# A change to a kernel

A Trainium2 kernel in raw Bass. Each change is traced through the code before it is run; then its result is given, and at the end why.

## The inputs

From the reference program:

~~~python
D_MODEL = 1024
BATCH = 1
SEQ = 1024
DEPTH = 2
DEC_BATCH = 8
DEC_SEQ = 4
PAST_LEN = 2048
PAGE_SIZE = 128
N_A_LAYERS = DEPTH // 2
N_B_LAYERS = DEPTH - N_A_LAYERS
HEAD_DIM = 64
HEADS_PER_GROUP = 4
DIL_GROUPS = ((128, 1), (512, 4), (2048, 16))
N_GROUPS = len(DIL_GROUPS)
N_HEADS = HEADS_PER_GROUP * N_GROUPS
ATT_WIDTH = N_HEADS * HEAD_DIM
PAD_MULT = math.lcm(*[w for w, _ in DIL_GROUPS])
N_BUCKETS = 32
MAX_DISTANCE = 2048
CONV_A_WIDTH = 31
D_FF = 2816
CONV_F_WIDTH = 3
N_MOD = 6
EPS = 1e-6
LN_EPS = 1e-5
NEG_INF = -1e30
kernel_name = 'yoco_conformer_dilated_attn_step'
_drawn_inputs = setup_inputs
def setup_inputs(seed: int = 0) -> dict:
    key = jax.random.key(seed)
    keys = iter(jax.random.split(key, 64))
    f32 = jnp.float32
    def nrm(shape, scale):
        return jax.random.normal(next(keys), shape, f32) * scale
    D = D_MODEL
    buf_w = [min(w, PAST_LEN) for w, _ in DIL_GROUPS]
    return {
        'x_prompt': nrm((BATCH, SEQ, D), 1.0),
        'x_sample': nrm((DEC_BATCH, DEC_SEQ, D), 1.0),
        'cache_kv_w128': nrm((DEC_BATCH, buf_w[0], 2, HEADS_PER_GROUP, HEAD_DIM), 1.0),
        'cache_kv_w512': nrm((DEC_BATCH, buf_w[1], 2, HEADS_PER_GROUP, HEAD_DIM), 1.0),
        'cache_kv_w2048': nrm((DEC_BATCH, buf_w[2], 2, HEADS_PER_GROUP, HEAD_DIM), 1.0),
        'state_conv_a': nrm((N_A_LAYERS, DEC_BATCH, CONV_A_WIDTH - 1, D), 0.5),
        'state_conv_ffn': nrm((DEPTH, DEC_BATCH, CONV_F_WIDTH - 1, 2 * D_FF), 1.0),
        'c_prompt': nrm((BATCH, D), 1.0),
        'c_sample': nrm((DEC_BATCH, D), 1.0),
        'w_mod': nrm((DEPTH, D, N_MOD * D), 0.5 * D ** -0.5),
        'b_mod': nrm((DEPTH, N_MOD * D), 0.02),
        'norm_mix': 1.0 + nrm((DEPTH, D), 0.05),
        'norm_ffn': 1.0 + nrm((DEPTH, D), 0.05),
        'a_w1': nrm((N_A_LAYERS, D, 2 * D), D ** -0.5),
        'a_b1': nrm((N_A_LAYERS, 2 * D), 0.02),
        'a_dw': nrm((N_A_LAYERS, CONV_A_WIDTH, D), CONV_A_WIDTH ** -0.5),
        'a_dwb': nrm((N_A_LAYERS, D), 0.02),
        'a_ln_g': 1.0 + nrm((N_A_LAYERS, D), 0.05),
        'a_ln_b': nrm((N_A_LAYERS, D), 0.02),
        'a_w2': nrm((N_A_LAYERS, D, D), D ** -0.5),
        'a_b2': nrm((N_A_LAYERS, D), 0.02),
        'w_mod_kv': nrm((D, 2 * D), 0.5 * D ** -0.5),
        'b_mod_kv': nrm((2 * D,), 0.02),
        'norm_kv': 1.0 + nrm((D,), 0.05),
        'w_kv': nrm((D, 2 * ATT_WIDTH), D ** -0.5),
        'w_q': nrm((N_B_LAYERS, D, ATT_WIDTH), D ** -0.5),
        'w_o': nrm((N_B_LAYERS, ATT_WIDTH, D), ATT_WIDTH ** -0.5),
        'rel_bias': nrm((N_BUCKETS, N_HEADS), 0.5),
        'f_wup': nrm((DEPTH, D, 2 * D_FF), D ** -0.5),
        'f_cw': nrm((DEPTH, CONV_F_WIDTH, 2 * D_FF), CONV_F_WIDTH ** -0.5),
        'f_cb': nrm((DEPTH, 2 * D_FF), 0.02),
        'f_wdown': nrm((DEPTH, D_FF, D), D_FF ** -0.5),
        'norm_f': 1.0 + nrm((D,), 0.05),
    }
def setup_inputs(seed=0):
    import zlib
    import numpy as np
    out = dict(_drawn_inputs(seed))
    spreads = {}
    factors = {'a_b1': 2.779,
     'a_dwb': 7.661,
     'a_ln_g': 5.22,
     'a_ln_b': 8.0,
     'a_b2': 8.0,
     'rel_bias': 5.342,
     'f_cb': 7.571}
    for name, (base, spread) in spreads.items():
        noise = np.random.default_rng([zlib.crc32(name.encode()), seed]).standard_normal(out[name].shape)
        drawn = base * np.exp(spread * noise) if base else spread * noise
        out[name] = __import__('jax').numpy.asarray(drawn.astype(out[name].dtype))
    for name, factor in factors.items():
        out[name] = (out[name] * factor).astype(out[name].dtype)
    return out
~~~

## The kernel

This version passes the check below. Parts that the changes do not touch are left out, as marked.

~~~python
from contextlib import ExitStack
import numpy as np
import concourse.bass as bass
from concourse import mybir
F = mybir.dt.float32
R = mybir.dt.float32r
ALU = mybir.AluOpType
ACT = mybir.ActivationFunctionType
AX = mybir.AxisListType.X
P = 128
D = 1024
KD = D // P
TP = 1024
NS, TS_ = 8, 4
TSAM = NS * TS_
T = TP + TSAM
NC = 3
CW = T // NC
DFF = 2816
NJ = DFF // P
# ... lines 21 to 27 left out
DIL = (1, 4, 16)
EPS, LN_EPS = 1e-6, 1e-5
NEG = -1e30
UNIT = 1024
A0, A1, D0, D1 = range(4)
UC = TP + 6 * NS
UL = UC + 6
FL = HA + TP + (HA + TS_) * NS
FS = HA + TP
FSEG = HA + TS_
# ... lines 38 to 50 left out
for _name, _uses, _raw in (
        ("w1", (8, 8, 0, 0), 0), ("w2", (2, 2, 2, 2), 0),
        ("ffn0", (21, 21, 12, 12), 0), ("kv", (3, 3, 3, 3), 0), ("q", (2, 2, 1, 1), 0),
        ("att", (9, 9, 9, 9), 1), ("wo", (2, 2, 2, 2), 0), ("ffn1", (21, 21, 12, 12), 0)):
    PHASES[_name] = (FIRST, tuple(LAND), tuple(SPLIT))
    for _s in range(4):
        LAND[_s] += _uses[_s]
        SPLIT[_s] += 0 if _raw else _uses[_s]
# ... lines 59 to 64 stand in the diff
        enter = ctx.enter_context
        enter(nc.sbuf_tensor("arena", [P, ARENA // 4], F))
        start = nc.sbuf_base - ARENA
        def at(name, shape, dt, off):
            return nc.alloc_sbuf_tensor_at(name, shape, dt, offset=start + off, align_bytes=8)
        o = 0
        x = at("x", [P, KD, T], F, o); o += KD * T * 4
        o_h = o
        h_hi = at("h_hi", [P, KD, T], R, o_h)
        h_lo = at("h_lo", [P, KD, T], R, o_h + KD * T * 4)
        o += 2 * KD * T * 4
        o_split = o
        w_hi = [at(f"w_hi{s}", [P, UNIT], R, o + 8192 * s) for s in range(4)]
        w_lo = [at(f"w_lo{s}", [P, UNIT], R, o + 8192 * s + 4096) for s in range(4)]
# ... lines 79 to 100 left out
        o_m = o
        full = [at(f"full{i}", [P, FL], F, o_m + 5312 * i) for i in range(2)]
        mu = at("mu", [P, T], F, o_m)
        ysq = at("ysq", [P, T], F, o_m + 4224)
        hist = at("hist", [P, 2 * NJ, 16], F, o_m)
        ostate = at("ostate", [P, 2 * NJ, 18], F, o_m + 2816)
        cwb = at("cwb", [P, 2 * NJ, 4], F, o_m + 5984)
        acc = at("acc", [P, T], F, o_m + 6720)
        vst = [at(f"vst{i}", [P, 4, P], F, o_m + 2048 * i) for i in range(4)]
        o += 10960
        mod = at("mod", [P, NMOD, 9], F, o); o += NMOD * 9 * 4
        prm = at("prm", [P, P_END], F, o); o += P_END * 4
        o_c = o
        cact = at("cact", [P, KD, 32], F, o_c + 1024)
# ... lines 115 to 121 stand in the diff
        tsam = at("tsam", [P, KD, TSAM], F, o_c)
        ysmp = at("ysmp", [P, TS_, NS], F, o); o += 128
# ... lines 124 to 132 left out
        kt = at("kt", [P, 6, T], F, o_h)
        v_sb = [at(f"v{g}", [P, 8, 256], F, o_h + 25344 + 8192 * g) for g in range(3)]
        lg = [at(f"logits{i}", [P, 2, 2, 256], F, o_h + 49920 + 4096 * i) for i in range(4)]
        stat = at("stat", [P, 3, 6, 2, 8], F, o_h + 66304)
        rsum = at("rsum", [P, 6, 2, 8], F, o_c + 1024)
        qt = at("qt", [P, 6, T], F, o_f)
# ... lines 139 to 151 stand in the diff
        s_sb = at("s_sb", [P, 384], F, o_m + 4096)
        sn_sb = at("sn_sb", [TSAM, 384], F, o_m + 5632)
        bsam = at("bsam", [P, 3, 160], F, o_m + 7168)
        lsam = at("lsam", [P, 3, 160], F, o_h + 49920 + 12288)
# ... lines 156 to 161 left out
        bank = [enter(nc.psum_tensor(f"bank{i}", [P, 512], F)) for i in range(8)]
# ... lines 163 to 181 left out
        def fetch(e, ph, s, n, k, first=False):
# ... lines 183 to 185 left out
            src = ins["ws"][n] if isinstance(n, int) else ins["ws"][bass.ds(n, 1)].rearrange("o p n -> p (o n)")
            e.dma_start(w_raw[s][:, :], src).then_inc(landed[s], 16)
# ... lines 188 to 191 left out
        def put_hi(e, ph, s, k, first=False):
# ... lines 193 to 195 left out
            e.tensor_copy(w_hi[s][:, :], w_raw[s][:, :]).then_inc(hi_done[s], 1)
        def put_lo(e, ph, s, k):
            e.wait_ge(hi_done[s], n_split(ph, s, k) + 1)
            e.tensor_tensor(w_lo[s][:, :], w_raw[s][:, :], w_hi[s][:, :].bitcast(F), ALU.subtract).then_inc(split[s], 1)
        def put(e, ph, s, k, first=False):
            put_hi(e, ph, s, k, first)
            put_lo(e, ph, s, k)
        def product(e, ph, s, k, b, job, hi, lo, nk=KD):
# ... lines 204 to 212 left out
        def product_pair(e, ph, job, a_n, first=False):
# ... lines 214 to 217 left out
            for kk in range(KD):
                for q, (w, a) in enumerate(((w_hi, h_hi), (w_lo, h_hi), (w_hi, h_lo))):
                    if q == 0:
                        e.wait_ge(h_hi_done, 8 * a_n + kk + 1)
                    elif q == 2:
                        e.wait_ge(h_ready[kk % 2], 4 * a_n + kk // 2 + 1)
# ... lines 224 to 230 left out
        def mod_fetch(e, g):
            for u in range(4):
# ... lines 233 to 235 left out
                src = ins["wm"][n] if isinstance(n, int) else ins["wm"][bass.ds(n, 1)].rearrange("o p n -> p (o n)")
                e.dma_start(w_mod[u][:, :], src).then_inc(mod_in[u], 16)
# ... lines 238 to 255 left out
        def take_rows(e, g, par):
# ... lines 257 to 259 left out
            nc.scalar.copy(mod_rows[par][:, :], bank[6][:, :]).then_inc(rows_taken, 1)
        def take_columns(e, g):
            e.wait_ge(turned, g + 1)
            for i in range(4):
                q = 4 * g + i
                qs = slice(q, q + 1) if isinstance(q, int) else bass.ds(q, 1)
                last = nc.scalar.activation(mod[:, qs, :].rearrange("p o n -> p (o n)"), bank[7][:, 9 * i:9 * i + 9],
                                            ACT.Identity, bias=prm[:, qs])
            last.then_inc(mod_done, 1)
# ... lines 269 to 303 left out
        def act_wide(e, rs, dst):
            e.wait_ge(wide, rs + 1)
            for b, w in ((0, 512), (1, 512), (2, TSAM)):
                last = nc.scalar.copy(dst[:, 512 * b:512 * b + w], bank[b][:, 0:w])
            last.then_inc(wide_sb, 1)
# ... lines 309 to 311 left out
        def dve_inverse_root(e, ch, r, rs, eps):
            e.wait_ge(col_sum, rs + 1)
            e.tensor_scalar(cols[:, 0, :], bank[6][:, 0:9], 1.0 / D, eps, ALU.mult, ALU.add).then_inc(col_val, 1)
# ... lines 315 to 319 left out
            e.tensor_tensor(cols[:, 4, :], cols[:, 1, :], cols[:, 3, :], ALU.mult).then_inc(col_inv, 1)
        def act_square(e, r, k, src, buf, need):
# ... lines 322 to 324 left out
            nc.scalar.activation(buf[k % 2][:, :], src[:, k, :], ACT.Square).then_inc(sq_done, 1)
        def dve_add_square(e, r, k, buf, into):
# ... lines 327 to 329 left out
            else:
                e.wait_ge(sq_added, 8 * r + k)
                e.tensor_tensor(into[:, :], into[:, :], buf[k % 2][:, :], ALU.add).then_inc(sq_added, 1)
# ... lines 333 to 340 left out
        def dve_ada(e, ch, a, q_shift, buf):
            nb = len(buf)
            for k in range(KD):
                if k >= nb:
                    e.wait_ge(h_ready[k % 2], 4 * a + (k - nb) // 2 + 1)
                e.tensor_tensor(buf[k % nb][:, 0:TP], x[:, k, 0:TP], rstd[:, 0:TP], ALU.mult).then_inc(h_pre, 1)
# ... lines 347 to 355 left out
        def act_ada(e, a, q_shift, buf):
            nb = len(buf)
            for k in range(KD):
# ... lines 359 to 363 left out
                nc.scalar.copy(h_hi[:, k, :], buf[k % nb][:, :]).then_inc(h_hi_done, 1)
# ... lines 365 to 383 left out
        def dve_result(e, ch, need, tbuf, gates, xm):
# ... lines 385 to 387 left out
            e.tensor_tensor(xm, xm, tbuf[:, :], ALU.add).then_inc(x_final, 1)
# ... lines 389 to 456 left out
        b_in = [sem(f"bias_in{i}") for i in range(4)]
        att_used = [sem(f"att_used{s}") for s in range(4)]
# ... lines 459 to 468 stand in the diff
            return a[:, 0:TP].rearrange("p (r i) -> p r i", r=d)[:, :, lo // d:hi // d]
        def as_residues(a, g):
            return a.rearrange("p (i r) -> p r i", r=DIL[g])
        def turned_half(copy, n, hp):
            u, q = n // 4, n % 4
            src, dst = bank[4 + hp], pt[n % 2][:, hp, :]
            if u % 3 < 2:
                lo = 0 if PREV[u % 3][2 * q] else P
# ... lines 477 to 488 stand in the diff
            e.dma_start(cact[:, :, 0:10], ins["ct"]).then_inc(params[0], 16)
            e.dma_start(prm[:, :], ins["prm"]).then_inc(params[1], 16)
            e.dma_start(ident[:, :], ins["ident"]).then_inc(params[2], 16)
# ... lines 492 to 494 left out
            for g in range(1, 4):
                mod_fetch(e, g)
                if g == 1:
                    for s in (A0, A1):
# ... lines 499 to 656 left out
        def _(e):
# ... lines 658 to 661 left out
            def set_taps(m):
                if m >= 2:
                    e.wait_ge(part_sum, m - 1)
                e.tensor_tensor(cwd[m % 2][:, :, :], ident[:, P:P + 32].unsqueeze(1).to_broadcast([P, NT, 32]),
                                prm[:, P_CW + NT * m:P_CW + NT * m + NT].unsqueeze(2).to_broadcast([P, NT, 32]),
                                ALU.mult).then_inc(taps_set, 1)
            def conv_sum(m):
# ... lines 669 to 672 left out
                e.tensor_tensor(ysum[:, :], ysum[:, :], ycv[:, m, :], ALU.add).then_inc(conv_done, 1)
# ... lines 674 to 693 left out
            for s in (A0, A1):
                put(e, "kv", s, 0)
            pool_lo(e, 3, ada_bufs)
            for s in (D0, D1):
                put(e, "kv", s, 0)
            for k in (1, 2):
                for s in range(4):
                    put(e, "kv", s, k)
            for s in (A0, A1):
                put(e, "q", s, 0)
# ... lines 704 to 722 stand in the diff
        def act_ffn(e, l, q_gate, after_last):
            ph, ff, jb, xb = f"ffn{l}", FF[l], JB[f"ffn{l}"], XB[f"ffn{l}"]
# ... lines 725 to 758 left out
            def z_hi_part(j, zi, f):
# ... lines 760 to 763 left out
                nc.scalar.copy(z_hi[zi][:, TP:T].rearrange("p (n t) -> p n t", t=TS_), cv_sam(cv[1])).then_inc(ff["zh"], 1)
# ... lines 765 to 776 left out
            with e.Fori(1, NG) as f:
# ... lines 778 to 780 left out
                if l == 0:
                    e.wait_ge(mod_used[3], f + NMG)
                    e.wait_ge(turned, f + NMG - 1)
                    nc.scalar.copy(mod_rowsf[:, :], bank[6][:, :]).then_inc(rows_taken, 1)
# ... lines 785 to 797 left out
        def act_attention(e):
            def exps(n):
                u, q = n // 4, n % 4
                e.wait_ge(at_["nm"], n + 1)
                for hp in range(2):
                    for i in range(2):
                        b = 2 * q + i
                        lo = 0 if PREV[u % 3][b] else P
                        last = nc.scalar.activation(lg[n % 4][:, hp, i, lo:256], lg[n % 4][:, hp, i, lo:256], ACT.Exp,
                                                    bias=stat[:, 1, u, hp, b:b + 1], accum_out=stat[:, 2, u, hp, b:b + 1])
                last.then_inc(at_["exp"], 1)
            def turned_away(n):
                e.wait_ge(at_["t_done"], TURN[n] + 1)
                if n >= 2:
                    e.wait_ge(at_["pv"], n - 1)
                turned_half(nc.scalar.copy, n, 0).then_inc(at_["t_act"], 1)
# ... lines 814 to 833 stand in the diff
            nc.scalar.activation(lsam[:, :, :], lsam[:, :, :], ACT.Exp, bias=cols[:, 1, 0:1], accum_out=cols[:, 2, 0:1]
                                 ).then_inc(handoff, 1)
            for n in range(NQ):
                turned_away(n)
                if n + 2 < NQ:
                    exps(n + 2)
                if n == 12:
# ... lines 841 to 856 stand in the diff
            nc.scalar.activation(cact[:, :, 0:10], cact[:, :, 0:10], ACT.Silu).then_inc(c_sem, 1)
            for k in range(KD):
# ... lines 859 to 868 left out
            def act_hi(s, k):
                e.wait_ge(used[s], n_split("w1", s, k))
                e.wait_ge(landed[s], 16 * n_land("w1", s, k) + 16)
                nc.scalar.copy(w_hi[s][:, :], w_raw[s][:, :]).then_inc(hi_done[s], 1)
            def part_away(m):
# ... lines 874 to 876 left out
                for hf in range(2):
                    last = nc.scalar.copy(part[:, 512 * hf:512 * hf + 512], bank[hf][:, :])
                last.then_inc(part_out, 1)
            for m in range(KD):
# ... lines 881 to 883 left out
                for c in range(NC):
                    last = nc.scalar.activation(sg[:, c * CW:(c + 1) * CW], bank[c][:, 0:CW], ACT.Sigmoid,
                                                bias=col(P_B1G, m))
                last.then_inc(job_free[0], 1)
# ... lines 888 to 909 left out
            for k in range(KD):
# ... lines 911 to 916 left out
                nc.scalar.copy(h_hi[:, k, :], (mu, ysq)[k % 2][:, :]).then_inc(h_hi_done, 1)
# ... lines 918 to 957 left out
        def dve_ffn(e, l, q_gate, r):
            ph, ff, jb, xb = f"ffn{l}", FF[l], JB[f"ffn{l}"], XB[f"ffn{l}"]
            def convs(j, ch):
                cb = j if isinstance(j, int) else None
                for w in range(2):
                    c0 = j + NJ * w
# ... lines 964 to 967 left out
                    e.scalar_tensor_tensor(cv[w][:, :], u[w][:, 2:2 + UC], cwb[:, cs, 2:3].rearrange("p o n -> p (o n)"),
                                           cv[w][:, :], ALU.mult, ALU.add).then_inc(ff["conv"][w], 1)
                e.wait_ge(ff["silu"], j + 1)
                e.wait_ge(ff["conv"][1], j + 1)
                e.tensor_tensor(cv[1][:, :], cv[0][:, :], cv[1][:, :], ALU.mult).then_inc(ff["mul"], 1)
# ... lines 973 to 992 left out
        def dve_attention(e):
# ... lines 994 to 999 left out
            def logits(n):
# ... lines 1001 to 1003 left out
                if n >= 4:
                    e.wait_ge(at_["t_done"], TURN[n - 4] + 1)
                e.wait_ge(at_["s_done"], n + 1)
                for hp in range(2):
                    for i in range(2):
                        b = 2 * q + i
                        lo = 0 if PREV[u % 3][b] else P
                        last = e.tensor_tensor_reduce(
                            lg[n % 4][:, hp, i, lo:256], bank[2 * (n % 2) + hp][:, i * 256 + lo:i * 256 + 256],
                            btab[:, u % 4, hp, lo:256], 1.0, NEG, ALU.add, ALU.max, stat[:, 0, u, hp, b:b + 1])
                last.then_inc(at_["s_free"], 1)
                e.wait_ge(at_["s_free"], n + 1)
                e.tensor_scalar(stat[:, 1, u, :, 2 * q:2 * q + 2], stat[:, 0, u, :, 2 * q:2 * q + 2], -1.0, None,
                                ALU.mult).then_inc(at_["nm"], 1)
            def normalise(n):
                u, q = n // 4, n % 4
                e.wait_ge(at_["rs"], n + 1)
                for hp in range(2):
                    for i in range(2):
                        b = 2 * q + i
                        lo = 0 if PREV[u % 3][b] else P
                        last = e.tensor_scalar(lg[n % 4][:, hp, i, lo:256], lg[n % 4][:, hp, i, lo:256],
                                               rsum[:, u, hp, b:b + 1], None, ALU.mult)
                last.then_inc(at_["norm"], 1)
            def inverse_sums(n):
                u, q = n // 4, n % 4
                e.wait_ge(at_["exp"], n + 1)
                e.reciprocal(rsum[:, u, :, 2 * q:2 * q + 2], stat[:, 2, u, :, 2 * q:2 * q + 2]).then_inc(at_["rs"], 1)
            def turned_away(n):
                e.wait_ge(at_["t_done"], TURN[n] + 1)
                if n >= 2:
                    e.wait_ge(at_["pv"], n - 1)
                turned_half(e.tensor_copy, n, 1).then_inc(at_["t_dve"], 1)
            def values_away(n):
                u, hb = n // 4, n % 4 // 2
                g, j = u % 3, u // 3
                e.wait_ge(at_["pv"], n + 1)
                d, src, dst = DIL[g], bank[6][:, :], orows[j][g]
                if d == 1:
                    last = e.tensor_copy(dst[:, 512 * hb:512 * hb + 512], src)
                else:
                    last = e.tensor_copy(as_residues(dst[:, :], g)[:, d // 2 * hb:d // 2 * (hb + 1), :],
# ... lines 1046 to 1081 stand in the diff
                    e.tensor_tensor(o_lo[:, 2 * gg + j, 0:TP], orows[j][gg][:, :], o_hi[:, 2 * gg + j, 0:TP].bitcast(F),
                                    ALU.subtract).then_inc(at_["o_ready"], 1)
            def samples_out():
# ... lines 1085 to 1088 left out
                e.tensor_copy(o_hi[:, :, TP:T], osam[:, :, :]).then_inc(at_["o_ready"], 1)
                e.wait_ge(at_["o_ready"], 4)
                e.tensor_tensor(o_lo[:, :, TP:T], osam[:, :, :], o_hi[:, :, TP:T].bitcast(F), ALU.subtract
                                ).then_inc(at_["o_ready"], 1)
# ... lines 1093 to 1099 left out
            for g in range(3):
                last = e.tensor_tensor_reduce(lsam[:, g, :], bank[5][:, 160 * g:160 * g + 160], bsam[:, g, :], 1.0, NEG,
# ... lines 1102 to 1104 left out
            e.tensor_scalar(cols[:, 1, 0:1], cols[:, 0, 3:4], -1.0, None, ALU.mult).then_inc(handoff, 1)
# ... lines 1106 to 1108 left out
            ch(e.reciprocal(cols[:, 3, 0:1], cols[:, 2, 0:1]))
            e.tensor_scalar(lsam[:, :, :], lsam[:, :, :], cols[:, 3, 0:1], None, ALU.mult).then_inc(handoff, 1)
# ... lines 1111 to 1113 left out
            for n in range(NQ):
                turned_away(n)
                if n + 1 < NQ:
                    inverse_sums(n + 1)
# ... lines 1118 to 1145 stand in the diff
            ch = Chain(e, dve)
            e.memset(cact[:, :, 10:32], 0.0)
# ... lines 1148 to 1160 left out
            def add_part(m):
                e.wait_ge(part_out, m + 1)
                e.wait_ge(conv_half[0], 9 * m + 9)
                e.tensor_tensor(ycv[:, m, 0:TP], ycv[:, m, 0:TP], part[:, :], ALU.add).then_inc(conv_all, 1)
            assert NV == 15
            for m in range(KD):
# ... lines 1167 to 1169 left out
                e.wait_ge(used[A1], n_split("w1", A1, m) + 1)
# ... lines 1171 to 1175 left out
                rows = fb[:, FS:FL].rearrange("p (n r) -> p n r", r=FSEG)
# ... lines 1177 to 1182 left out
                for w in range(NV):
                    tap = prm[:, P_DW + m * CA + w:P_DW + m * CA + w + 1]
                    dst = (y[:, 0:TP], odd[:, :])[w % 2]
                    if w == 0:
                        last = e.tensor_scalar(dst, fb[:, 0:TP], tap, col(P_DWB, m), ALU.mult, ALU.add)
                    elif w == 1:
                        last = e.tensor_scalar(dst, fb[:, 1:1 + TP], tap, None, ALU.mult)
                    else:
                        e.wait_ge(conv_half[w % 2], (9, 7)[w % 2] * m + w // 2)
                        last = e.scalar_tensor_tensor(dst, fb[:, w:w + TP], tap, dst, ALU.mult, ALU.add)
                    last.then_inc(conv_half[w % 2], 1)
                    if m > 0 and w == 8:
                        add_part(m - 1)
                    if w >= 10 and w < 14:
                        t = w - 10
                        e.tensor_tensor(prod[:, t, :, :], rows[:, :, t:t + CA],
                                        prm[:, P_DW + m * CA:P_DW + m * CA + CA].unsqueeze(1).to_broadcast([P, NS, CA]),
                                        ALU.mult).then_inc(smp_part, 1)
                e.wait_ge(smp_part, 5 * m + 4)
                e.tensor_reduce(ysmp[:, :, :], prod[:, :, :, :], AX, ALU.add).then_inc(smp_part, 1)
                e.wait_ge(conv_half[0], 9 * m + 8)
                e.wait_ge(conv_half[1], 7 * m + 7)
                e.tensor_tensor(y[:, 0:TP], y[:, 0:TP], odd[:, :], ALU.add).then_inc(conv_half[0], 1)
                e.wait_ge(smp_part, 5 * m + 5)
                e.tensor_scalar(y[:, TP:T].rearrange("p (n t) -> p t n", t=TS_), ysmp[:, :, :], col(P_DWB, m), None,
                                ALU.add).then_inc(conv_smp, 1)
            add_part(KD - 1)
            e.wait_ge(col_sum, 2)
            e.tensor_scalar(cols[:, 0, :], bank[6][:, 0:9], 1.0 / D, None, ALU.mult).then_inc(mean_col, 1)
# ... lines 1212 to 1216 left out
            for k in range(KD):
                e.tensor_tensor(ycv[:, k, :], ycv[:, k, :], mu[:, :], ALU.subtract).then_inc(centred, 1)
# ... lines 1219 to 1223 left out
            for k in range(KD):
                e.wait_ge(centred, 8)
                e.tensor_tensor(ycv[:, k, :], ycv[:, k, :], rstd[:, :], ALU.mult).then_inc(h_pre, 1)
# ... lines 1227 to 1247 left out
            for n in range(18):
# ... lines 1249 to 1251 left out
                if n % 3 < 2:
                    last = e.tensor_copy(vst[n % 4][:, :, :].rearrange("p b n -> p (b n)"), bank[6 + n % 2][:, :])
                else:
                    last = e.tensor_copy(vst[n % 4][0:TSAM, 0, :], bank[6 + n % 2][0:TSAM, 0:P])
                last.then_inc(v_free[n % 2], 1)
# ... lines 1257 to 1274 left out
        def pe_ffn(e, l, a):
# ... lines 1276 to 1279 left out
            def down(f, job):
                e.wait_ge(split[D0], n_split(ph, D0, f) + 2)
                e.wait_ge(split[D1], n_split(ph, D1, f) + 2)
                def half(m, zi):
# ... lines 1284 to 1336 left out
        def pe_attention(e):
# ... lines 1338 to 1360 left out
            def scores(n):
# ... lines 1362 to 1365 left out
                for i in range(2):
                    b = 2 * q + i
                    pv = PREV[g][b]
# ... lines 1369 to 1374 left out
            def turn(n):
                u, q = n // 4, n % 4
                e.wait_ge(at_["norm"], n + 1)
                if n:
                    for a in ("t_act", "t_dve"):
                        e.wait_ge(at_[a], TURN[n])
# ... lines 1381 to 1386 left out
                mm.then_inc(at_["t_done"], 1)
            def values(n):
                u, q = n // 4, n % 4
                g, j = u % 3, u // 3
                for a in ("t_act", "t_dve"):
                    e.wait_ge(at_[a], TURN[n] + 1)
                if n >= 2 and q % 2 == 0:
                    e.wait_ge(at_["o_free"], n // 2)
                for i in range(2):
                    b = 2 * q + i
                    halves = (0, 1) if PREV[g][b] else (1,)
                    for half in halves:
                        cc = (i * 2 + half) * P
                        for hp in range(2):
                            h = 2 * j + hp
                            mm = e.matmul(bank[6][64 * hp:64 * hp + 64, (b % 4) * P:(b % 4 + 1) * P],
# ... lines 1403 to 1416 stand in the diff
                e.wait_ge(landed[s], 16 * (n_land("att", s, k) + 1))
                m = n - 18
                for pr in range(2):
                    if m < 16:
                        g, q0 = 1 + m // 8, TS_ * (m % 8)
                        for t in range(TS_):
                            cc = ((2 * g + pr) * TSAM + q0 + t) * 2
                            mm = e.matmul(bank[7][:, cc:cc + 2], w_raw[s][:, t * 256 + pr * P:t * 256 + pr * P + P],
                                          pc[:, cc:cc + 2], start=False, stop=(m == 17), skip_group_check=True)
# ... lines 1426 to 1439 left out
            for g in range(3):
                e.transpose(bank[4][:, P * g:P * g + P], lsam[:, g, 0:P], eye)
                mm = e.transpose(bank[5][0:TSAM, P * g:P * g + P], lsam[:, g, P:160], eye)
# ... lines 1443 to 1445 left out
            for c in range(6):
                e.matmul(bank[7][:, 64 * c:64 * c + 64], vn[:, P * c:P * c + P], pn[:, 64 * c:64 * c + 64],
                         start=(c == 0), stop=False, skip_group_check=True)
            for n in range(NQ):
                turn(n)
                if n + 2 < NQ:
                    scores(n + 2)
                if n % 4 == 0 and n < 12:
                    for a in ((1,), (4,), (5, 6))[n // 4]:
                        e.wait_ge(att_in[a], 16)
# ... lines 1456 to 1465 stand in the diff
            e.wait_ge(consts, 1)
            e.wait_ge(c_sem, 1)
# ... lines 1468 to 1531 left out
            def turn_values(c):
                e.wait_ge(job_free[c % 2], JB["k"] + (c + 6) // 2 + 1)
                for part in range(3):
# ... lines 1535 to 1539 left out
                    else:
                        for b in range(4):
                            t0 = (4 * part + b) * P
                            mm = e.transpose(bank[6 + n % 2][:, b * P:(b + 1) * P], kst[c % 2][:, t0:t0 + P], eye)
# ... lines 1544 to 1547 left out
                if c > 6:
                    turn_values(c - 7)
            turn_values(5)
# ... lines 1551 to 1572 stand in the diff
            keep_busy(e, 18)
            pe_sum(e, 5, acc, (sq_added, 40))
# ... lines 1575 to 1636 left out
def cache_units(caches):
    units = []
    for kv in range(2):
# ... lines 1640 to 1648 left out
        for n4 in range(2):
            cc = c[4 * n4:4 * n4 + 4]
            if kv == 0:
                units.append(cc.reshape(4, P, 2, P).transpose(3, 0, 2, 1).reshape(P, UNIT))
# ... lines 1653 to 1658 stand in the diff
    c = np.concatenate([i["c_prompt"], i["c_sample"], np.zeros((1, D), np.float32)], axis=0)
    prm = [chunks(i["b_mod"][0]), chunks(i["b_mod_kv"]), chunks(i["b_mod"][1]), chunks(i["norm_mix"][0]),
# ... lines 1661 to 1665 left out
    cwb = np.stack([np.stack([*i["f_cw"][l].reshape(3, 2 * NJ, P), i["f_cb"][l].reshape(2 * NJ, P)]) for l in range(2)])
    rel = np.concatenate([i["rel_bias"], np.full((1, 12), NEG, np.float32)], axis=0)
# ... lines 1668 to 1671 left out
    bias_s = np.stack([np.concatenate([
        np.stack([rel[at_s[g], 4 * g + 2 * j + hp] for hp in range(2)], axis=1).reshape(64, 160)
        for j in range(2)]) for g in range(3)], axis=1)
    caches = [i["cache_kv_w128"], i["cache_kv_w512"], i["cache_kv_w2048"]]
    d = {
# ... lines 1677 to 1680 left out
        "ct": c.reshape(10, KD, P).transpose(2, 1, 0),
        "prm": np.concatenate(prm, axis=1),
# ... lines 1683 to 1689 stand in the diff
        "kvs0": (NS, (SPAN - TS_) * 512), "kvs1": (NS, (4 * SPAN - TS_) * 512), "kvs2": (NS, (16 * SPAN - TS_) * 512),
        "kvz": (4, P, UNIT)}
def assemble(o):
# ... lines 1693 to 1696 left out
    for g, d in enumerate(DIL):
# ... lines 1698 to 1715 left out
def kernel(**inputs):
# ... lines 1717 to 1720 left out
    ins = {k: nc.dram_tensor(f"in_{k}", a.shape, F, kind="ExternalInput").ap() for k, a in d.items()}
# ... lines 1722 to 1725 left out
~~~

## The check

Each version is built for the chip and then run in the instruction-level simulator with its race detector on. The run must end, and the outputs must be finite and agree with the reference within bounds. A version can fail by a data race, a semaphore race, a deadlock, NaN or inf, wrong values, a read of memory that it has not written, or a refusal by the build. The simulator fills memory that was never written with NaN and refuses most reads of bytes that still belong to an earlier tile.

## Change 1, to the kernel above

~~~diff
--- before.py
+++ after.py
@@ -59,6 +59,11 @@
     FIRST += 0 if _raw else sum(_uses)
 N_ATT = 36
 NMG = 18
+I_B4 = P + 32
+I_B16 = I_B4 + P + 3
+I_M4 = I_B16 + P + 14
+I_M16 = I_M4 + 4
+I_END = I_M16 + 8
 ARENA = 228160
 def program(nc, ins, outs):
     with ExitStack() as ctx:
@@ -115,7 +120,7 @@
         o = o_c + 2048
         gain = at("gain", [P, KD, 9], F, o); o += 288
         b2g = at("b2g", [P, KD], F, o); o += 32
-        ident = at("ident", [P, P + 32], F, o); o += 640
+        ident = at("ident", [P, I_END], F, o); o += -(-I_END * 4 // 32) * 32
         eye = ident[:, 0:P]
         ones = at("ones", [P, 2], F, o); o += 32
         cols = at("cols", [P, 6, 9], F, o); o += 224
@@ -139,13 +144,12 @@
         btab = at("btab", [P, 4, 2, 256], F, o_f + 25344)
         o_hi = at("o_hi", [P, 6, T], R, o_h)
         o_lo = at("o_lo", [P, 6, T], R, o_f)
-        lse = [at(f"lse{g}", [P, TP], F, o_split + 4096 * g) for g in range(3)]
-        top = at("top", [P, TP], F, o_split + 12288)
-        rz = at("rz", [P, TP], F, o_split + 16384)
         orow = [at(f"orow{g}", [P, TP], F, o_split + 20480 + 4096 * g) for g in range(3)]
-        o_v = o_h + 25344
-        mix = [(lse, top, rz), ([at(f"lse_b{g}", [P, TP], F, o_v + 4096 * g) for g in range(3)],
-                                at("top_b", [P, TP], F, o_v + 12288), at("rz_b", [P, TP], F, o_v + 16384))]
+        mk4 = at("mk4", [P, 2, 8, 4], F, o_m + 4096)
+        mk16 = at("mk16", [P, 2, 8, 8], F, o_m + 4352)
+        nat = at("nat", [P, 3, 16], F, o_m + 4864)
+        ntop = at("ntop", [P, 16], F, o_m + 5056)
+        nrz = at("nrz", [P, 16], F, o_m + 5120)
         pt = [at(f"pt{i}", [P, 2, 512], F, (o_m, o_e)[i]) for i in range(2)]
         orows = [orow, [at(f"orow_b{g}", [P, TP], F, (o_e + 4096, o_e + 8192, o_h + 49920)[g]) for g in range(3)]]
         assert o_e + 12288 <= ARENA
@@ -459,10 +463,10 @@
         handoff = sem("sample_handoff")
         at_ = {x: sem(f"att_{x}") for x in (
             "s_done", "s_free", "nm", "exp", "rs", "norm", "t_done", "t_act", "t_dve", "pv", "o_free", "ln", "lse",
-            "sub", "e", "w", "z", "hi", "o_ready", "chain")}
+            "sub", "e", "w", "nat", "hi", "o_ready", "chain")}
         NQ = 24
-        TURN = [n + min(max(n - 14, 0), 3) for n in range(NQ)]
-        SPREAD = [15, 17, 19, 27, 28, 29]
+        TURN = [n + min(max(n - 17, 0), 3) for n in range(NQ)]
+        SPREAD = [18, 20, 22, 27, 28, 29]
         PREV = [[b > 0 for b in range(8)], [b % 2 == 1 for b in range(8)], [False] * 8]
         def branch_view(a, g, lo, hi):
             d = DIL[g]
@@ -477,12 +481,8 @@
                 return copy(dst[:, lo:512], src[:, lo:512])
             return copy(dst.rearrange("p (b k) -> p b k", b=2)[:, :, P:256],
                         src[:, :].rearrange("p (b k) -> p b k", b=2)[:, :, P:256])
-        def spread_half(copy, j, gg, hb):
-            d, rows, src = DIL[gg], mix[j][0][gg], bank[4 + hb]
-            if d == 1:
-                return copy(rows[:, 512 * hb:512 * hb + 512], src[:, :])
-            return copy(as_residues(rows[:, :], gg)[:, d // 2 * hb:d // 2 * (hb + 1), :],
-                        src[:, :].rearrange("p (r i) -> p r i", r=d // 2))
+        def spread_bank(j, gg, hb):
+            return (6 if (j, gg) == (1, 1) else 4) + hb
         block = enter(nc.Block())
         @block.sync
         def _(e):
@@ -704,19 +704,10 @@
             pool_lo(e, 4, tmp)
             for c in range(2, 6):
                 put(e, "q", c % 4, c // 4)
-            def weigh(j):
-                e.wait_ge(at_["o_free"], 6 * j + 6)
-                for gg in range(3):
-                    e.wait_ge(at_["e"], 3 * j + gg + 1)
-                    e.tensor_tensor(orows[j][gg][:, :], orows[j][gg][:, :], mix[j][0][gg][:, :], ALU.mult
-                                    ).then_inc(at_["w"], 1)
-            weigh(0)
             e.wait_ge(at_["o_ready"], 3)
-            for s in range(4):
-                put(e, "wo", s, 0)
-            weigh(1)
-            for s in range(4):
-                put(e, "wo", s, 1)
+            for k in range(2):
+                for s in range(4):
+                    put(e, "wo", s, k)
             pool_ffn_first(e, 1)
             pool_lo(e, 5, ada_bufs)
             pool_ffn(e, 1)
@@ -814,20 +805,13 @@
             def logs(j):
                 e.wait_ge(at_["rs"], 12 * j + 12)
                 nc.scalar.activation(stat[:, 2, 3 * j:3 * j + 3], stat[:, 2, 3 * j:3 * j + 3], ACT.Ln).then_inc(at_["ln"], 1)
-            def spread_away(j, gg):
-                e.wait_ge(at_["t_done"], SPREAD[3 * j + gg] + 1)
-                if j == 1:
-                    e.wait_ge(at_["pv"], NQ)
-                spread_half(nc.scalar.copy, j, gg, 0).then_inc(at_["t_act"], 1)
             def weights(j):
-                lse = mix[j][0]
-                for gg in range(3):
-                    e.wait_ge(at_["sub"], 3 * j + gg + 1)
-                    nc.scalar.activation(lse[gg][:, :], lse[gg][:, :], ACT.Exp).then_inc(at_["e"], 1)
-            def outputs(j):
-                for gg in range(3):
-                    e.wait_ge(at_["z"], 3 * j + gg + 1)
-                    nc.scalar.copy(o_hi[:, 2 * gg + j, 0:TP], orows[j][gg][:, :]).then_inc(at_["hi"], 1)
+                e.wait_ge(at_["sub"], j + 1)
+                nc.scalar.activation(nat[:, :, :], nat[:, :, :], ACT.Exp).then_inc(at_["e"], 1)
+            def output(j, gg):
+                for a in ("t_act", "t_dve"):
+                    e.wait_ge(at_[a], SPREAD[3 * j + gg] + 1)
+                nc.scalar.copy(o_hi[:, 2 * gg + j, 0:TP], orows[j][gg][:, :]).then_inc(at_["hi"], 1)
             exps(0)
             exps(1)
             e.wait_ge(handoff, 5)
@@ -841,16 +825,13 @@
                     logs(0)
                 if n == 22:
                     logs(1)
-                if 14 <= n < 17:
-                    spread_away(0, n - 14)
-                if n == 19:
+                if n == 15:
                     weights(0)
-                if n == 21:
-                    outputs(0)
+                if 18 <= n < 21:
+                    output(0, n - 18)
+            weights(1)
             for gg in range(3):
-                spread_away(1, gg)
-            weights(1)
-            outputs(1)
+                output(1, gg)
         @block.scalar
         def _(e):
             e.wait_ge(params[0], 16)
@@ -1046,36 +1027,34 @@
                                          src.rearrange("p (r i) -> p r i", r=d // 2))
                 last.then_inc(at_["o_free"], 1)
             def lse_sum(j):
+                lse = stat[:, 2, 3 * j:3 * j + 3]
                 e.wait_ge(at_["ln"], j + 1)
-                e.tensor_tensor(stat[:, 2, 3 * j:3 * j + 3], stat[:, 2, 3 * j:3 * j + 3], stat[:, 0, 3 * j:3 * j + 3],
-                                ALU.add).then_inc(at_["lse"], 1)
-            def spread_away(j, gg):
+                ch(e.tensor_tensor(lse, lse, stat[:, 0, 3 * j:3 * j + 3], ALU.add))
+                for g, mk, m0, w in ((1, mk4, I_M4, 4), (2, mk16, I_M16, 8)):
+                    last = e.tensor_tensor(mk.rearrange("p h b k -> p (h b) k"),
+                                           stat[:, 2, 3 * j + g].rearrange("p h b -> p (h b)").unsqueeze(2)
+                                           .to_broadcast([P, 16, w]),
+                                           ident[:, m0:m0 + w].unsqueeze(1).to_broadcast([P, 16, w]), ALU.mult)
+                last.then_inc(at_["lse"], 1)
+            def relative(j):
+                e.tensor_copy(nat[:, 0, :], stat[:, 2, 3 * j].rearrange("p h b -> p (h b)"))
+                e.wait_ge(at_["nat"], j + 1)
+                ch(e.tensor_copy(nat[:, 1:3, :].rearrange("p g c -> p (g c)"), bank[7][:, 384 + 32 * j:416 + 32 * j]))
+                ch(e.tensor_reduce(ntop[:, :], nat.rearrange("p g c -> p c g"), AX, ALU.max))
+                e.tensor_tensor(nat[:, :, :], nat[:, :, :], ntop[:, :].unsqueeze(1).to_broadcast([P, 3, 16]), ALU.subtract
+                                ).then_inc(at_["sub"], 1)
+            def weights(j):
+                e.wait_ge(at_["e"], j + 1)
+                ch(e.tensor_reduce(nrz[:, :], nat.rearrange("p g c -> p c g"), AX, ALU.add))
+                ch(e.reciprocal(nrz[:, :], nrz[:, :]))
+                e.tensor_tensor(nat[:, :, :], nat[:, :, :], nrz[:, :].unsqueeze(1).to_broadcast([P, 3, 16]), ALU.mult
+                                ).then_inc(at_["w"], 1)
+            def weigh(j, gg):
                 e.wait_ge(at_["t_done"], SPREAD[3 * j + gg] + 1)
-                if j == 1:
-                    e.wait_ge(at_["pv"], NQ)
-                spread_half(e.tensor_copy, j, gg, 1).then_inc(at_["t_dve"], 1)
-            def weights(j):
-                lse, top, _ = mix[j]
-                for a in ("t_act", "t_dve"):
-                    e.wait_ge(at_[a], SPREAD[3 * j + 1] + 1)
-                ch(e.tensor_tensor(top[:, :], lse[0][:, :], lse[1][:, :], ALU.max))
-                for a in ("t_act", "t_dve"):
-                    e.wait_ge(at_[a], SPREAD[3 * j + 2] + 1)
-                ch(e.tensor_tensor(top[:, :], top[:, :], lse[2][:, :], ALU.max))
-                for gg in range(3):
-                    e.tensor_tensor(lse[gg][:, :], lse[gg][:, :], top[:, :], ALU.subtract).then_inc(at_["sub"], 1)
-            def weight_sum(j):
-                lse, _, rz = mix[j]
-                e.wait_ge(at_["e"], 3 * j + 2)
-                ch(e.tensor_tensor(rz[:, :], lse[0][:, :], lse[1][:, :], ALU.add))
-                e.wait_ge(at_["e"], 3 * j + 3)
-                ch(e.tensor_tensor(rz[:, :], rz[:, :], lse[2][:, :], ALU.add))
-                ch(e.reciprocal(rz[:, :], rz[:, :]))
-            def outputs(j):
-                rz = mix[j][2]
-                for gg in range(3):
-                    e.wait_ge(at_["w"], 3 * j + gg + 1)
-                    e.tensor_tensor(orows[j][gg][:, :], orows[j][gg][:, :], rz[:, :], ALU.mult).then_inc(at_["z"], 1)
+                e.wait_ge(at_["o_free"], 6 * j + 6)
+                for hb, a in ((0, "t_act"), (1, "t_dve")):
+                    half = orows[j][gg][:, 512 * hb:512 * hb + 512]
+                    e.tensor_tensor(half, half, bank[spread_bank(j, gg, hb)][:, :], ALU.mult).then_inc(at_[a], 1)
             def outputs_lo(j):
                 for gg in range(3):
                     e.wait_ge(at_["hi"], 3 * j + gg + 1)
@@ -1118,28 +1097,26 @@
                     normalise(n + 1)
                 if n + 2 < NQ:
                     logits(n + 2)
-                if n % 2 == 1:
+                if n % 2 == 1 and n < NQ - 1:
                     values_away(n)
                 if n == 13:
                     lse_sum(0)
-                if 14 <= n < 17:
-                    spread_away(0, n - 14)
-                if n == 18:
+                if n == 14:
+                    relative(0)
+                if n == 16:
                     weights(0)
-                if n == 19:
-                    weight_sum(0)
-                if n == 20:
-                    outputs(0)
+                if 17 <= n < 20:
+                    weigh(0, n - 17)
                 if n == 21:
                     outputs_lo(0)
                     samples_out()
-                if n == 22:
+                if n == 23:
                     lse_sum(1)
+            values_away(NQ - 1)
+            relative(1)
+            weights(1)
             for gg in range(3):
-                spread_away(1, gg)
-            weights(1)
-            weight_sum(1)
-            outputs(1)
+                weigh(1, gg)
             outputs_lo(1)
         @block.vector
         def _(e):
@@ -1403,14 +1380,29 @@
                                           v_sb[g][:, b - 1 + half, 64 * h:64 * h + 64], pt[n % 2][:, hp, cc:cc + P],
                                           start=(half == halves[0]), stop=(half == 1))
                 mm.then_inc(at_["pv"], 1)
+            def natural(j):
+                e.wait_ge(at_["lse"], j + 1)
+                c0 = 384 + 32 * j
+                for r in range(4):
+                    e.matmul(bank[7][:, c0:c0 + 16], ident[:, I_B4 + 3 - r:I_B4 + 3 - r + P],
+                             mk4[:, :, 2 * r:2 * r + 2, :].rearrange("p h b k -> p h (b k)"),
+                             start=False, stop=(r == 3), skip_group_check=True)
+                for b in range(8):
+                    mm = e.matmul(bank[7][:, c0 + 16:c0 + 32], ident[:, I_B16 + 14 - 2 * b:I_B16 + 14 - 2 * b + P],
+                                  mk16[:, :, b, :], start=False, stop=(b == 7), skip_group_check=True)
+                mm.then_inc(at_["nat"], 1)
             def spread(j, gg):
-                e.wait_ge(at_["lse"], j + 1)
-                for a in ("t_act", "t_dve"):
-                    e.wait_ge(at_[a], SPREAD[3 * j + gg])
+                e.wait_ge(at_["w"], j + 1)
+                if (j, gg) == (1, 1):
+                    e.wait_ge(at_["o_free"], 12)
+                    e.wait_ge(at_["o_ready"], 5)
+                else:
+                    for a in ("t_act", "t_dve"):
+                        e.wait_ge(at_[a], SPREAD[3 * j + gg] - (gg == 2 and j == 1))
                 for b in range(8):
                     for hp in range(2):
-                        mm = e.matmul(bank[4 + b // 4][64 * hp:64 * hp + 64, b % 4 * P:b % 4 * P + P],
-                                      stat[:, 2, 3 * j + gg, hp, b:b + 1].to_broadcast([P, 64]), eye, start=True, stop=True)
+                        mm = e.matmul(bank[spread_bank(j, gg, b // 4)][64 * hp:64 * hp + 64, b % 4 * P:b % 4 * P + P],
+                                      nat[:, gg, 8 * hp + b:8 * hp + b + 1].to_broadcast([P, 64]), eye, start=True, stop=True)
                 mm.then_inc(at_["t_done"], 1)
             def sample_values(n):
                 s, k = n % 4, n // 4
@@ -1456,10 +1448,12 @@
                 if 1 <= n < 19:
                     sample_values(17 + n)
                 values(n)
-                if 14 <= n < 17:
-                    spread(0, n - 14)
-            for gg in range(3):
-                spread(1, gg)
+                if n == 14:
+                    natural(0)
+                if 17 <= n < 20:
+                    spread(0, n - 17)
+            natural(1)
+            return spread
         @block.tensor
         def _(e):
             e.wait_ge(params[2], 16)
@@ -1551,22 +1545,30 @@
             product_pair(e, "q", JB["q"], 4)
             for c in range(2, 6):
                 product(e, "q", c % 4, c // 4, c % 2, JB["q"] + c // 2, h_hi, h_lo)
-            pe_attention(e)
+            spread = pe_attention(e)
+            def out_part(s, kk):
+                for q, (w, a) in enumerate(((w_hi, o_hi), (w_hi, o_lo), (w_lo, o_hi))):
+                    for c in range(NC):
+                        mm = e.matmul(bank[3 * s + c][:, 0:CW], w[s][:, kk * P:(kk + 1) * P],
+                                      a[:, kk, c * CW:(c + 1) * CW], start=(kk == 0 and q == 0),
+                                      stop=(kk == 5 and q == 2))
+                return mm
+            e.wait_ge(at_["o_ready"], 5)
             for s in (A0, A1):
                 e.wait_ge(split[s], n_split("wo", s, 0) + 1)
                 e.wait_ge(job_free[s], JB["wo"])
-            for a in ("t_act", "t_dve"):
-                e.wait_ge(at_[a], SPREAD[5] + 1)
-            for pair in range(2):
-                e.wait_ge(at_["o_ready"], 5 if pair == 0 else 8)
+                if s == A1:
+                    for gg in range(3):
+                        spread(1, gg)
+                    for a in ("t_act", "t_dve"):
+                        e.wait_ge(at_[a], SPREAD[5] + 1)
+                for kk in (0, 2, 4):
+                    out_part(s, kk)
+            for gg in range(3):
+                e.wait_ge(at_["o_ready"], 6 + gg)
                 for s in (A0, A1):
-                    for kk in (pair, 2 + pair, 4 + pair):
-                        for q, (w, a) in enumerate(((w_hi, o_hi), (w_hi, o_lo), (w_lo, o_hi))):
-                            for c in range(NC):
-                                mm = e.matmul(bank[3 * s + c][:, 0:CW], w[s][:, kk * P:(kk + 1) * P],
-                                              a[:, kk, c * CW:(c + 1) * CW], start=(kk == 0 and q == 0),
-                                              stop=(kk == 5 and q == 2))
-                    if pair == 1:
+                    mm = out_part(s, 2 * gg + 1)
+                    if gg == 2:
                         mm.then_inc(used[s], 1)
             for m in range(2, KD):
                 product(e, "wo", m % 4, m // 4, m % 2, JB["wo"] + m // 2, o_hi, o_lo, nk=6)
@@ -1653,6 +1655,10 @@
             else:
                 units.append(cc.transpose(1, 0, 2).reshape(P, UNIT))
     return np.stack(units)
+def token_order():
+    p, c = np.arange(P)[:, None], np.arange(P + 14)[None, :]
+    return (c[:, :P + 3] == 4 * (p % 32) + 3, c == 16 * (p % 8) + p // 64 + 14,
+            p // 32 == np.arange(4)[None, :], p % 64 // 8 == np.arange(8)[None, :])
 def lay_out(i):
     i = {k: np.asarray(v) for k, v in i.items()}
     xa = np.concatenate([i["x_prompt"][0], i["x_sample"].reshape(TSAM, D)], axis=0)
@@ -1683,7 +1689,7 @@
         "cwb": cwb.transpose(0, 3, 2, 1),
         "hist_a": i["state_conv_a"][0].reshape(NS, HA, KD, P).transpose(2, 3, 0, 1).reshape(KD, P, NS * HA),
         "hist_f": i["state_conv_ffn"].reshape(2, NS, 2, 2 * NJ, P).transpose(0, 4, 3, 1, 2).reshape(2, P, 2 * NJ, 16),
-        "ident": np.concatenate([np.eye(P, dtype=np.float32), np.tile(np.eye(32, dtype=np.float32), (4, 1))], axis=1),
+        "ident": np.concatenate([np.eye(P), np.tile(np.eye(32), (4, 1)), *token_order()], axis=1).astype(np.float32),
     }
     return {k: np.ascontiguousarray(v) for k, v in d.items()}
 OUTS = {"yt": (P, KD, T), "cap": (KD, P, 9 * HA), "cfo": (2, P, 2 * NJ, 18), "kt": (6, P, T), "v": (T, 768),
~~~

### Trace

1. The diff in order.
- Constants I_B4=160, I_B16=291, I_M4=433, I_M16=437, I_END=445. `ident` grows from 640 to 1792 bytes.
- `lse`/`top`/`rz`/`mix` go. `mk4`, `mk16`, `nat`, `ntop`, `nrz` lie at o_m+4096 to o_m+5184.
- Semaphore `z` becomes `nat`; TURN and SPREAD change; `spread_bank` gives banks 4/5, or 6/7 for (1,1).
- Pool drops `weigh`; ACT gets one `weights` and `output`; DVE gets `relative`, `weights`, `weigh`.
- PE gets `natural` (bank 7, columns 384 to 447) and a new `spread`, and `wo` is reordered around `out_part`.
- The host adds `token_order`.

2. Host masks. Widths 128+32+131+142+4+8 = 445, equal to I_END. For d=4, block 2r+half and partition p hold token 512*half+4p+r, so natural block 4*half+p//32 and row 4*(p%32)+r. `ident[:, I_B4+3-r+m]` is one when m=4*(p%32)+r, a match. For d=16, block b holds residue 2b+p//64, row 16*(p%8)+2b+p//64, block p%64//8. The slice at 14-2b gives exactly that. The layout 8*hp+block fits `spread`. The values are right.

3. Space. `ident` adds 1152 bytes; lines 79 to 100 are left out, so no total can be formed. The new buffers fill 256+512+192+64+64 = 1088 bytes over `s_sb` (4096 to 5632). pt0 ends at 4096. The `pc` declaration is left out, so nothing shows it in that range.

4. Turn counts. TURN[17]=17, spread(0,0) is index 18=SPREAD[0], TURN[18]=19, spread(0,1)=20, TURN[19]=21, spread(0,2)=22, TURN[20]=23, TURN[23]=26, then 27, 28, 29. All agree with PE order.

5. Can two engines raising `t_act` race? spread(0,0) waits t_act>=18, all of ACT's copies 0 to 17. DVE's weigh(0,0) waits t_done>=19 and makes it 19. ACT's copy 18 needs turn(18), which waits 19. For j=1, spread(1,2) waits 28, met by weigh(1,0), first in DVE order. The increments are ordered.

6. Deadlock. lse_sum(0) at DVE n=13 feeds natural(0) at PE n=14, after values(14), whose t waits are met by turned_away(14). relative(0) on DVE n=14 feeds ACT weights(0) at 15, DVE weights at 16, spread at 17. ACT output(0,2) at 20 needs weigh(0,2) at DVE 19. outputs_lo at 21 needs hi=3. At the tail, lse_sum(1) waits ln 2 from ACT n=22, whose rs 24 comes from DVE n=22. No cycle appears.

7. Is `kt` still read when ACT writes `o_hi` earlier? output(0,0..2) come after exps(20..22), so scores up to those are done. Remaining scores belong to u=5, g=2, j=1, while the writes hit rows 0, 2, 4. Under either natural row numbering u=5 is row 5, untouched. The index itself is on a left-out line.

8. Reuse of `nat` and the masks. relative(1) follows weigh(0,2), which waited for spread(0,2), the last PE reader. The mk buffers were released by the `nat` wait. The unchained copy of nat[:,0,:] is followed by a chained later DVE instruction, so its result is completed before the reduce.

9. Bits in bank 7. The first sample matmul (c==0) starts the bank over all 128 rows, and no later printed write there uses start until spread(1,1). By the Trainium skill's PSUM page, columns never written since have clear bits, so `natural`'s first write overwrites and the later ones add. The sums are right in both column ranges.

10. Tail of `wo`. `out_part` for A0 uses banks 0 to 2. o_ready 5 comes after logits(23) in DVE order, so those banks are free. A1 uses banks 3 to 5, behind t_act/t_dve>=30, hence after weigh(1,2). spread(1,1) in banks 6/7 waits o_free 12 and o_ready 5, and w=2 covers relative(1)'s read of bank 7. Counts 6, 7, 8 match outputs_lo(1). kk==0 starts each bank and kk==5 stops it. Pool puts wait o_ready 3, so orow has been read.

11. Who else touches bank 7 during relative(0)? DVE n=14 runs turned_away(14), inverse_sums(15), normalise(15) (norm=16), logits(16), then `bank[7][:, 384:416]` is read after nat>=1. PE after natural(0) goes to n=15: turn(15) waits norm>=16 and t_act,t_dve>=15, all raised before the read. scores(17) reuses the banks of scores(15), whose logits ran at DVE n=13. Then sample_values(32) waits only `landed[s]` and writes `bank[7][:, cc:cc+2]`, all partitions.

12. Does anything make PE wait for that read? `sub` is awaited by ACT only, at n=15 after exps(17). values(15) comes after the sample matmuls. The first PE wait dependent on relative(0) is `w` in spread(0,0) at n=17; at least sample_values(32) is free before it, possibly more. The read needs `nat`, so it can lie anywhere beside those writes.

13. The columns are disjoint (0 to 383 against 384 to 415), so no data word is shared. The Trainium skill's PSUM page says disjoint columns of the same bank and quadrant still collide for TensorE write against VectorE read, and that guarding must be by bank and quadrant. Before this change no visible attention read of bank 7 fell among the sample matmuls. natural(1)/relative(1) have no such neighbour, since the sample matmuls ended at n=18 and samples_out ran at DVE n=21.

14. In time, turn(15) and scores(17) separate natural(0) from the next bank 7 write, while the copy is 32 columns, so an actual overlap may not occur on a favourable schedule. By ordering alone the pair is open.

15. Forecast: numbers, counts and reuse hold. The one gap is DVE's bank 7 read in relative(0) beside PE's sample_values writes, a bank conflict that no semaphore orders. It is possible rather than certain, and a checker that goes by bytes would let it through. Space for `ident` is the smaller residual risk.

Verdict before the run: it fails with a data race (chance of passing: 50 in 100).

### Result

The version failed with a data race.

~~~text
PsumBankConflict: PSUM bank conflict (core 0): DVE READ(bank7) and the earlier PE WRITE(bank7) both use PSUM bank 7, partitions 0-31, and nothing orders them: the earlier instruction is PE instruction #9282 and engine DVE is only synchronized with PE instructions through #9268.
Prior Instruction I-11883 :  PE Matmult out=[dt.float32@bank7_set+306:[[512, 128], [1, 2]]] in=[dt.float32@pc_155_set+306:[[384, 128], [1, 2]], dt.float32@w_raw0_60_set+256:[[1024, 128], [1, 128]]] start_tensor_calc=False stop_tensor_calc=False tile_size=(128, 128) tile_position=(0, 0) 
Current Instruction I-4918 : DVE TensorCopy wait:S[att_nat]>=1 out=[dt.float32@nat_141_set+16:[[48, 128], [1, 32]]] in=[dt.float32@bank7_set+384:[[512, 128], [1, 32]]]  update:S[att_chain]++1
~~~

## Trying a fix

Steps 11 to 13 found it: the message's write at `bank7_set+306` is `cc` = 306, so `sample_values(32)` at PE n=15, and the read at +384 is `relative(0)`. PE must wait for that read; `sub` follows the copy through `ch`, so one wait before that call suffices.

~~~diff
--- before.py
+++ after.py
@@ -1446,4 +1446,6 @@
                     for a in ((1,), (4,), (5, 6))[n // 4]:
                         e.wait_ge(att_in[a], 16)
+                if n == 15:
+                    e.wait_ge(at_["sub"], 1)
                 if 1 <= n < 19:
                     sample_values(17 + n)
~~~

Every bank 7 write after `natural(0)` now follows the read. No cycle arises: `relative(0)` needs `nat` and DVE work up to `logits(16)`, whose scores PE issued at n=14. The second `sub` increment comes later on DVE, after the counted one, so the count stays safe. Left-out placement of `pc` against `mk4`, and later faults in the reordered tail, which the first error may have hidden, remain the main risks. Chance of passing: 76 in 100.

The patched version passed the check.

The pass confirms that `sub` orders the bank 7 read before `sample_values(32)` and that the check finds no second fault; it shows nothing of a chip, on which the patched version was not run. The wait is a cure. It orders slightly more than the fault needs: `sub` comes two DVE instructions after the copy, so PE also holds `sample_values(32)` through the maximum and the subtract. `relative(1)` needs no such wait, since `spread(1,1)` waits `w`.

## Why change 1 failed

The Trainium skill's PSUM page decides the case: TensorE and VectorE must be kept apart by bank and quadrant, not by columns. A wait on `nat` orders the copy only after the writes before it, and holds no later write back. Before the change, the `spread_away` copies read banks 4 and 5, and no printed DVE read of bank 7 fell among the sample matmuls. Overlap on a chip (not run) would raise `PSUM_COLLISION` and may return wrong data, per that page.

The trace in hindsight. Steps 11 to 13 decided it and reached the real pair. Step 12 is false in "The first PE wait dependent on relative(0) is `w` in spread(0,0) at n=17": `values(15)` already waits `t_dve`>=16, raised by DVE's `turned_away(15)` after `relative(0)`. So "possibly more" is false too: of the sample calls, only `sample_values(32)` is exposed.

The message settles the doubt in step 15 about a checker going by bytes: this one goes by bank. The patched version's pass settles the space doubt for `ident`. Step 3 rested on the left-out `pc` declaration, step 7 on a left-out row index, and step 8 assumed that a later chained wait covers the unchained copy; the pass shows no fault from any of them.

To carry over. When a change adds a VectorE or ScalarE access to a PSUM bank and quadrant that TensorE goes on writing, at whatever columns, find the wait, direct or through other waits, that holds the next TensorE write there until the access is done; a wait on the data being read orders only the earlier writes.
